# A change to a kernel

A Trainium2 kernel in Tile. Each change is traced through the code before it is run; then its result is given, and at the end why.

## The inputs

From the reference program:

~~~python
D_MODEL = 1024
BATCH = 1
SEQ = 512
DEPTH = 2
D_MIX = D_MODEL
D_SGU = D_MIX // 2
SGU_GROUPS = 4
SGU_GROUP_DIM = D_SGU // SGU_GROUPS
CHUNK = 128
D_ATTN = D_MIX - D_SGU
N_HEADS = 4
HEAD_DIM = D_ATTN // N_HEADS // 2
V_HEAD_DIM = 2 * HEAD_DIM
ROT_DIM = HEAD_DIM // 4
ROPE_THETA = 500000.0
Q_BLOCK = 128
D_FF = 2816
CONV_WIDTH = 3
EPS = 1e-6
D_IN = 2 * D_SGU + 3 * D_ATTN
kernel_name = "hybrid_sgu_diffattn_convffn"
_first_inputs = setup_inputs
_narrow_inputs = setup_inputs
~~~

The reference program's inputs, by name, type and shape:

~~~text
x: float32 [1, 512, 1024]
positions: int32 [1, 512]
attn_norm: float32 [2, 1024]
w_in: float32 [2, 1024, 2560]
sgu_v_norm: float32 [2, 512]
sgu_w_spatial: float32 [2, 4, 128, 128]
sgu_b_spatial: float32 [2, 4, 128]
lambda_q1: float32 [2, 64]
lambda_k1: float32 [2, 64]
lambda_q2: float32 [2, 64]
lambda_k2: float32 [2, 64]
subln_gain: float32 [2, 128]
w_out: float32 [2, 1024, 1024]
ffn_norm: float32 [2, 1024]
w_up: float32 [2, 1024, 5632]
conv_w: float32 [2, 3, 5632]
conv_b: float32 [2, 5632]
w_down: float32 [2, 2816, 1024]
final_norm: float32 [1024]
~~~

## The kernel

This version passes the check below.

~~~python
import math
from collections import deque
from contextlib import ExitStack
from functools import partial
import numpy as np
import concourse.bass as bass
import concourse.tile as tile
from concourse import mybir
from concourse._compat import with_exitstack
from concourse.masks import make_identity
F32 = mybir.dt.float32
F32R = mybir.dt.float32r
BF16 = mybir.dt.bfloat16
I32 = mybir.dt.int32
AF = mybir.ActivationFunctionType
ALU = mybir.AluOpType
PSUM = bass.MemoryType.PSUM
P = 128
S = 512
D = 1024
KD = D // P
NT = S // P
DEPTH = 2
D_SGU = 512
NG = 4
NH = 4
HD = 64
ROT = 16
HALF = ROT // 2
D_FF = 2816
NF = D_FF // P
EPS = 1e-6
THETA = 500000.0
FF_SPLIT = (12, 10)
HEAD_LATE = 6
MIX_AT = (9, 10, 12, 13)
NEG = -1e30
C_AN = 0
C_FN = C_AN + DEPTH * KD
C_LN = C_FN + DEPTH * KD
C_CW = C_LN + KD
C_CB = C_CW + DEPTH * 2 * NF * 3
C_SL = C_CB + DEPTH * 2 * NF
C_VN = C_SL + DEPTH
N_PAR = C_VN + DEPTH * NG
def _pieces():
    out, rest = [], 2.0 * math.pi
    for _ in range(4):
        e = math.floor(math.log2(rest))
        q = 2.0 ** (e - 11)
        c = math.floor(rest / q) * q
        out.append(c)
        rest -= c
    return out
TWO_PI = _pieces()
MAGIC = 1.5 * 2.0**23
@with_exitstack
def trunk(ctx: ExitStack, tc, a, out):
    nc = tc.nc
    pool = lambda name, bufs, **kw: ctx.enter_context(tc.tile_pool(name=name, bufs=bufs, **kw))
    cp = pool("cp", 1)
    wp = pool("wp", 3)
    sp = pool("sp", 43)
    ap_ = pool("ap", 2)
    tp = pool("tp", 12)
    sm = pool("sm", 6)
    lp = pool("lp", 1)
    ps_mm = pool("ps_mm", 4, space=PSUM)
    ps_sc = pool("ps_sc", 2, space=PSUM)
    ps_tr = pool("ps_tr", 2, space=PSUM)
    def slot(name):
        return sp.tile([P, S], F32R, tag="s", name=name)
    def fslot(name):
        return sp.tile([P, S], F32, tag="s", name=name)
    def tmp(name, n=S):
        return tp.tile([P, 514], F32, tag="t", name=name)[:, :n]
    def mm_bank(name):
        return ps_mm.tile([P, S], F32, tag="mm", name=name)
    def tr_bank(name):
        return ps_tr.tile([P, S], F32, tag="tr", name=name)
    pinned = [False]
    last = {}
    order = mybir.DependencyInfo(mybir.DependencyClass.NoSync, mybir.DependencyReason.DATA)
    def pin(i):
        if pinned[0]:
            i = i.ins
            if i.engine in last:
                tc.add_manual_dep(i, last[i.engine], order, reason="order")
            last[i.engine] = i.name
    class Ordered:
        def __init__(self, engine):
            self.engine = engine
        def __getattr__(self, op):
            return lambda *args, **kw: pin(getattr(self.engine, op)(*args, **kw))
    pe, act, dve, gps = Ordered(nc.tensor), Ordered(nc.scalar), Ordered(nc.vector), Ordered(nc.gpsimd)
    mm, transpose = pe.matmul, pe.transpose
    hT = [cp.tile([P, S], F32, tag=f"hT{m}", name=f"hT{m}") for m in range(KD)]
    par = cp.tile([P, N_PAR], F32, name="par")
    nc.scalar.dma_start(out=par[:, :C_CW], in_=a["par"][:, :C_CW])
    warm = cp.tile([P, 1], F32, name="warm")
    dve.memset(warm, 0.0)
    act.activation(warm, warm, AF.Sin)
    zeros = cp.tile([P, S], BF16, name="zeros")
    nc.vector.memset(zeros, 0.0)
    idle = mm_bank("idle")
    for i in range(9):
        mm(idle, zeros[:, :P], zeros, start=True, stop=True)
    specs = []
    for l in range(DEPTH):
        specs += [a["w_in"][l, c] for c in range(20)]
        specs += [a["w_out"][l, c] for c in range(8)]
        for half in range(2):
            lo = 0 if half == 0 else FF_SPLIT[0] // 2
            hi = lo + FF_SPLIT[half] // 2
            specs += [a["w_up"][l, c] for c in range(4 * lo, 4 * hi)]
            for c in range(4):
                w = a["w_dn%d" % half][l, c]
                specs += [w[:, k * 256 : min(k + 4, FF_SPLIT[half]) * 256] for k in range(0, FF_SPLIT[half], 4)]
    loaded = []
    AHEAD = 2
    def block(i):
        while len(loaded) <= min(i + AHEAD, len(specs) - 1):
            j = len(loaded)
            n = specs[j].shape[-1]
            if j >= len(specs) - 6:
                loaded.append(kept(j, n))
                continue
            raw = wp.tile([P, 1024], F32, tag="raw", name=f"raw{j}", bufs=2)[:, :n]
            h = wp.tile([P, 1024], F32R, tag="wh", name=f"wh{j}")[:, :n]
            lo = wp.tile([P, 1024], F32R, tag="wl", name=f"wl{j}")[:, :n]
            if j < KD // 4:
                for k in range(4):
                    m = 4 * j + k
                    c = slice(k * 256, (k + 1) * 256)
                    nc.sync.dma_start(out=hT[m], in_=a["xT"][m])
                    nc.sync.dma_start(out=raw[:, c], in_=specs[j][:, c])
                    if m < 2:
                        dve.tensor_copy(h[:, c], raw[:, c])
                    norm.scaled(m)
                    if m >= 2:
                        act.copy(h[:, c], raw[:, c])
                    dve.tensor_sub(lo[:, c], raw[:, c], h.bitcast(F32)[:, c])
                    if m < 4:
                        norm.squared(m, True)
            else:
                nc.sync.dma_start(out=raw, in_=specs[j])
                act.copy(h, raw)
                mixer = j % (len(specs) // DEPTH) < 28
                eng = gps if mixer and j > 2 or j % 3 == 1 else dve
                eng.tensor_sub(lo, raw, h.bitcast(F32))
            loaded.append((h, lo))
        return loaded[i]
    def kept(j, n):
        raw = wp.tile([P, 1024], F32, tag="raw", name=f"raw{j}", bufs=2)[:, :n]
        nc.sync.dma_start(out=raw, in_=specs[j])
        parts = []
        for o in range(0, n, S):
            h, lo = slot(f"wh{j}_{o}"), slot(f"wl{j}_{o}")
            r = raw[:, o : o + S]
            act.copy(h, r)
            (gps if (o // S + j) % 2 else dve).tensor_sub(lo, r, h.bitcast(F32))
            parts += [(h[:, c : c + 256], lo[:, c : c + 256]) for c in (0, 256)]
        return parts
    nxt = [0]
    def next_block():
        nxt[0] += 1
        return block(nxt[0] - 1)
    def feat_step(banks, x, w, col, first, last):
        (xh, xl), (h, lo) = x, w
        for j, b in enumerate(banks):
            c = slice(col + j * P, col + j * P + P)
            mm(b, h[:, c], xh, start=first, stop=False)
            mm(b, h[:, c], xl, start=False, stop=False)
            mm(b, lo[:, c], xh, start=False, stop=last)
    def feat_gemm(banks, xs):
        for k, x in enumerate(xs):
            if k % 4 == 0:
                w = next_block()
            feat_step(banks, x, w, k % 4 * 256, k == 0, k == len(xs) - 1)
            yield
    def tok_gemm(banks, xs):
        for k, (xh, xl) in enumerate(xs):
            if k % 4 == 0:
                h, lo = next_block()
            c = slice(k % 4 * 256, (k % 4 + 1) * 256)
            last = k == len(xs) - 1
            for t in range(NT):
                ts = slice(t * P, (t + 1) * P)
                o = banks[t // 2][:, t % 2 * 256 : t % 2 * 256 + 256]
                mm(o, xh[:, ts], h[:, c], start=k == 0 and t % 2 == 0, stop=False)
                mm(o, xh[:, ts], lo[:, c], start=False, stop=False)
                mm(o, xl[:, ts], h[:, c], start=False, stop=last and t % 2 == 1)
            yield
    def run(steps, n=None):
        for i, _ in enumerate(steps):
            if due:
                due.popleft()()
            if i + 1 == n:
                break
    due = deque()
    def nothing():
        pass
    def flush():
        while due:
            due.popleft()()
    ident = cp.tile([P, P], F32, name="ident")
    make_identity(nc, ident)
    mask = cp.tile([P, S], F32, name="mask")
    gps.memset(mask, 0.0)
    gps.affine_select(
        out=mask[:, S - P :], in_=mask[:, S - P :], compare_op=ALU.is_ge, fill=NEG,
        base=0, pattern=[[-1, P]], channel_multiplier=1,
    )
    CT = cp.tile([P, S], F32, name="CT")
    ST = cp.tile([P, S], F32, name="ST")
    wides = []
    def rotary_tables():
        W = NT * HALF
        posf = sm.tile([P, NT], F32, tag="posf", name="posf", bufs=1)
        v = nc.vector
        v.tensor_copy(posf, posi)
        T = lambda n: sm.tile([P, W], F32, tag=n, name=n, bufs=1)
        r = T("rr")
        v.tensor_tensor(
            out=r.rearrange("p (t f) -> p t f", f=HALF),
            in0=posf.unsqueeze(2).to_broadcast([P, NT, HALF]),
            in1=invf.unsqueeze(1).to_broadcast([P, NT, HALF]),
            op=ALU.mult,
        )
        def turns(name, unit):
            k = T(name)
            v.tensor_scalar(k, r, 1.0 / (2.0 * math.pi) / unit, MAGIC, op0=ALU.mult, op1=ALU.add)
            v.tensor_scalar(k, k, MAGIC, unit, op0=ALU.subtract, op1=ALU.mult)
            return k
        def less(k, c):
            v.scalar_tensor_tensor(r, k, -TWO_PI[c], r, op0=ALU.mult, op1=ALU.add)
        k1 = turns("k1", 2.0**24)
        less(k1, 0)
        less(k1, 1)
        k2 = turns("k2", 2.0**12)
        less(k2, 0)
        less(k1, 2)
        less(k2, 1)
        k3 = turns("k3", 1.0)
        less(k3, 0)
        less(k3, 1)
        less(k2, 2)
        less(k3, 2)
        less(k1, 3)
        less(k2, 3)
        v.tensor_scalar(r, r, math.pi, -math.pi, op0=ALU.min, op1=ALU.max)
        cs = T("cs")
        v.tensor_scalar(cs, r, -1.0, None, op0=ALU.mult)
        v.tensor_tensor(out=cs, in0=cs, in1=r, op=ALU.max)
        v.tensor_scalar(cs, cs, -1.0, math.pi / 2, op0=ALU.mult, op1=ALU.add)
        sn = T("sn")
        nc.scalar.activation(sn, r, AF.Sin)
        nc.scalar.activation(cs, cs, AF.Sin)
        for nm, src, dst, fill in (("c", cs, CT, 1.0), ("s", sn, ST, 0.0)):
            wide = tp.tile([P, 514], F32, tag="t", name=f"wide{nm}")[:, :S]
            nc.gpsimd.memset(wide, fill)
            w5 = wide.rearrange("p (t c x f) -> p t c x f", t=NT, c=2, f=HALF)
            s3 = src.rearrange("p (t f) -> p t f", f=HALF)
            for c in range(2):
                if nm == "c":
                    v.tensor_copy(w5[:, :, c, 0, :], s3)
                else:
                    v.tensor_scalar(w5[:, :, c, 0, :], s3, -1.0, None, op0=ALU.mult)
                v.tensor_copy(w5[:, :, c, 1, :], s3)
            wides.append((nm, wide, dst))
    def rotary_turn():
        for nm, wide, dst in wides:
            bank = tr_bank(f"rot{nm}")
            for t in range(NT):
                transpose(bank[:, t * P : (t + 1) * P], wide[:, t * P : (t + 1) * P], ident)
            dve.tensor_copy(dst, bank)
    SHUF = [(i + HALF if i < HALF else i - HALF if i < ROT else i) for i in range(32)]
    def rsqrt(x, n, name):
        y = sm.tile([P, n], F32, tag=f"rs{n}", name=name, bufs=4)
        t = sm.tile([P, n], F32, tag=f"rt{n}", name=f"{name}t", bufs=2)
        v = nc.vector
        v.tensor_scalar(y.bitcast(I32), x.bitcast(I32), -0.5, 1597463007.0, op0=ALU.mult, op1=ALU.add)
        v.tensor_scalar(x, x, -0.5, None, op0=ALU.mult)
        for _ in range(3):
            v.tensor_mul(t, x, y)
            v.tensor_mul(t, t, y)
            v.scalar_tensor_tensor(y, t, 1.5, y, op0=ALU.add, op1=ALU.mult)
        return y
    class Norm:
        def __init__(self, tag, gcol):
            self.tag, self.gcol = tag, gcol
            self.acc = lp.tile([P, S], F32, tag="acc", name=f"acc_{tag}", bufs=1)
            self.parts = []
        def feed(self, m):
            self.scaled(m)
            self.squared(m)
        def scaled(self, m):
            g = par[:, self.gcol + m : self.gcol + m + 1]
            h = slot(f"gh{m}_{self.tag}")
            lo = slot(f"gl{m}_{self.tag}")
            act.activation(h, hT[m], AF.Identity, scale=g)
            dve.scalar_tensor_tensor(lo, hT[m], g, h.bitcast(F32), op0=ALU.mult, op1=ALU.subtract)
            self.parts.append((h, lo))
        def squared(self, m, on_pool=False):
            sq = self.acc if m == 0 else tmp(f"sq{m}_{self.tag}")
            if on_pool:
                gps.tensor_mul(sq, hT[m], hT[m])
            else:
                act.activation(sq, hT[m], AF.Square)
            if m > 0:
                (dve if m == KD - 1 or m > 4 and self.tag == "a0" else gps).tensor_add(self.acc, self.acc, sq)
        def sums(self):
            bank = tr_bank(f"ss_{self.tag}")
            for t in range(NT):
                transpose(bank[:, t * P : (t + 1) * P], self.acc[:, t * P : (t + 1) * P], ident)
            ss = sm.tile([P, NT], F32, tag="ss", name=f"ss_{self.tag}", bufs=2)
            dve.reduce_sum(ss, bank.rearrange("p (t d) -> p t d", t=NT), axis=mybir.AxisListType.X)
            nc.vector.tensor_scalar(ss, ss, 1.0 / D, EPS, op0=ALU.mult, op1=ALU.add)
            self.rcol = rsqrt(ss, NT, f"rcol_{self.tag}")
        def rows(self):
            rb = tr_bank(f"sr_{self.tag}")
            for t in range(NT):
                transpose(
                    rb[:, t * P : (t + 1) * P], self.rcol[:, t : t + 1].to_broadcast([P, P]), ident
                )
            self.rstd = lp.tile([P, S], F32, tag="rstd", name=f"rstd_{self.tag}")
            nc.scalar.copy(self.rstd, rb)
    def split(name, src, eng=None):
        h, lo = slot(f"{name}h"), slot(f"{name}l")
        act.copy(h, src)
        (eng or dve).tensor_sub(lo, src, h.bitcast(F32))
        return h, lo
    posi = sm.tile([P, NT], I32, tag="posi", name="posi", bufs=1)
    nc.scalar.dma_start(out=posi, in_=a["pos"])
    invf = sm.tile([P, HALF], F32, tag="invf", name="invf", bufs=1)
    nc.scalar.dma_start(out=invf, in_=a["invf"].partition_broadcast(P))
    norm = Norm("a0", C_AN)
    pinned[0] = True
    block(0)
    for m in range(4, KD):
        norm.squared(m)
    rotary_tables()
    nc.sync.dma_start(out=par[:, C_CW:], in_=a["par"][:, C_CW:])
    for l in range(DEPTH):
        lam_init = 0.8 - 0.6 * float(np.exp(-0.3 * l))
        xs = norm.parts
        lamv = tmp(f"lamv{l}", 4 * HD).rearrange("p (v d) -> p v d", d=HD)
        nc.sync.dma_start(out=lamv, in_=a["lam"][l].rearrange("(v d) -> v d", d=HD).partition_broadcast(P))
        bsb = lp.tile([P, NG, P], F32, tag="bsb", name=f"bsb{l}")
        nc.sync.dma_start(out=bsb, in_=a["b_s"][l].partition_broadcast(P))
        wsp = tmp(f"wsp{l}").rearrange("p (g q) -> p g q", g=NG)
        nc.sync.dma_start(out=wsp, in_=a["w_sT"][l])
        def small():
            lpr = sm.tile([P, 2, HD], F32, tag="lpr", name=f"lpr{l}", bufs=1)
            dve.tensor_mul(lpr, lamv[:, 0::2, :], lamv[:, 1::2, :])
            lsum = sm.tile([P, 2], F32, tag="lsum", name=f"lsum{l}", bufs=1)
            dve.reduce_sum(lsum, lpr, axis=mybir.AxisListType.X)
            act.activation(lsum, lsum, AF.Exp)
            nlam = sm.tile([P, 1], F32, tag="nlam", name=f"nlam{l}", bufs=2)
            dve.tensor_sub(nlam, lsum[:, 1:2], lsum[:, 0:1])
            dve.tensor_scalar(nlam, nlam, -lam_init, None, op0=ALU.add)
            sgain = sm.tile([P, 1], F32, tag="sgain", name=f"sgain{l}", bufs=2)
            dve.tensor_scalar(sgain, par[:, C_SL + l : C_SL + l + 1], 1.0 - lam_init, None, op0=ALU.mult)
            return nlam, sgain
        ws_h = lp.tile([P, NG, P], F32R, tag="wsh", name=f"wsh{l}")
        ws_l = lp.tile([P, NG, P], F32R, tag="wsl", name=f"wsl{l}")
        def spatial():
            gps.affine_select(
                out=wsp, in_=wsp, compare_op=ALU.is_ge, fill=0.0, base=0,
                pattern=[[0, NG], [1, P]], channel_multiplier=-1,
            )
            act.copy(ws_h, wsp)
            gps.tensor_sub(ws_l, wsp, ws_h.bitcast(F32))
        qs, ks = [None] * NH, [None] * NH
        va = [lp.tile([P, NH, 2, P], F32R, tag=f"va{t}", name=f"va{t}_{l}") for t in range(NT)]
        scale = HD**-0.5
        def rope(banks, store, at, name):
            t1, sh = [None, None], [None, None]
            def turn(j):
                sh[j] = tmp(f"{name}{l}_{at + j}sh")
                dve.stream_shuffle(sh[j], banks[j], SHUF)
                t1[j] = tmp(f"{name}{l}_{at + j}t1")
                dve.tensor_mul(t1[j], banks[j], Cr)
                gps.tensor_mul(sh[j], sh[j], Sr)
                gps.tensor_add(t1[j], t1[j], sh[j])
            def part(j):
                store[at + j] = split(f"{name}{l}_{at + j}", t1[j])
            due.extend([partial(turn, 0), partial(turn, 1), partial(part, 0), partial(part, 1)])
        def queries(hp):
            banks = [mm_bank(f"q{2 * hp + j}_{l}") for j in range(2)]
            yield from feat_gemm(banks, xs)
            rope(banks, qs, 2 * hp, "q")
        def keys(hp):
            banks = [mm_bank(f"k{2 * hp + j}_{l}") for j in range(2)]
            yield from feat_gemm(banks, xs)
            rope(banks, ks, 2 * hp, "k")
        def values(hp):
            banks = [mm_bank(f"va{b}_{hp}_{l}") for b in range(2)]
            yield from tok_gemm(banks, xs)
            def view(t):
                src = banks[t // 2][:, t % 2 * 256 : t % 2 * 256 + 256].rearrange("p (h d) -> p h d", h=2)
                return src, va[t][:, 2 * hp : 2 * hp + 2], norm.rcol[:, t : t + 1]
            def high(t):
                src, dst, r = view(t)
                act.activation(dst[:, :, 0], src, AF.Identity, scale=r)
            def low(t):
                src, dst, r = view(t)
                dve.scalar_tensor_tensor(
                    dst[:, :, 1], src, r, dst.bitcast(F32)[:, :, 0], op0=ALU.mult, op1=ALU.subtract
                )
            due.extend([
                lambda: (high(0), high(1)), lambda: (low(0), low(1), high(2), high(3)), lambda: (low(2), low(3)),
            ])
        vg, us, ya, ys = [None] * 2, [None] * NG, [None] * NH, [None] * NG
        def gate_values(gp):
            banks = [mm_bank(f"vs{b}_{gp}_{l}") for b in range(2)]
            yield from tok_gemm(banks, xs)
            gs = sm.tile([P, 8], F32, tag="gs", name=f"gs{l}_{gp}", bufs=2)
            vts, sqs = [None] * 2, [None] * 2
            r = []
            def gelu(b):
                vts[b] = tmp(f"vs{l}_{gp}_{b}")
                for x in range(2):
                    c = slice(x * 256, x * 256 + 256)
                    t = 2 * b + x
                    act.activation(vts[b][:, c], banks[b][:, c], AF.Gelu_apprx_tanh, scale=norm.rcol[:, t : t + 1])
            def square(b):
                sqs[b] = tmp(f"vq{l}_{gp}_{b}")
                act.activation(sqs[b], vts[b], AF.Square)
            def sums():
                for b in range(2):
                    dve.reduce_sum(
                        gs[:, 4 * b : 4 * b + 4], sqs[b].rearrange("p (x d) -> p x d", d=P), axis=mybir.AxisListType.X
                    )
                nc.vector.tensor_scalar(gs, gs, 1.0 / P, EPS, op0=ALU.mult, op1=ALU.add)
                r.append(rsqrt(gs, 8, f"gr{l}_{gp}"))
            def normed(b):
                v3 = vts[b].rearrange("p (x d) -> p x d", d=P)
                rb = r[0][:, 4 * b : 4 * b + 4].unsqueeze(2).to_broadcast([P, 4, P])
                dve.tensor_tensor(out=v3, in0=v3, in1=rb, op=ALU.mult)
            def parts():
                vg[gp] = [split(f"vg{l}_{gp}_{b}", vts[b]) for b in range(2)]
            due.extend([
                partial(gelu, 0), partial(gelu, 1), lambda: (square(0), square(1)), sums, nothing, nothing,
                lambda: (normed(0), normed(1)), parts,
            ])
        def gates(c):
            banks = [mm_bank(f"u{2 * c + j}_{l}") for j in range(2)]
            yield from feat_gemm(banks, xs)
            def one(j):
                us[2 * c + j] = fslot(f"u{2 * c + j}_{l}")
                dve.tensor_mul(us[2 * c + j], banks[j], norm.rstd)
            due.extend([partial(one, 0), partial(one, 1)])
        def gelu(g):
            act.activation(us[g], us[g], AF.Gelu_apprx_tanh)
        def mix(g):
            bm = mm_bank(f"mx{l}_{g}")
            for t in range(NT):
                osl = bm[:, t * P : (t + 1) * P]
                vh, vl = vg[g // 2][t // 2]
                o = (t % 2 * 2 + g % 2) * P
                vsl = slice(o, o + P)
                mm(osl, vh[:, vsl], ws_h[:, g, :], start=True, stop=False)
                mm(osl, vh[:, vsl], ws_l[:, g, :], start=False, stop=False)
                mm(osl, vl[:, vsl], ws_h[:, g, :], start=False, stop=True)
            def biased():
                ys[g] = fslot(f"y{l}_{g}")
                dve.scalar_tensor_tensor(
                    ys[g].rearrange("p (c q) -> p c q", c=NT),
                    bm.rearrange("p (c q) -> p c q", c=NT),
                    par[:, C_VN + l * NG + g : C_VN + l * NG + g + 1],
                    bsb[:, g, :].unsqueeze(1).to_broadcast([P, NT, P]),
                    op0=ALU.mult, op1=ALU.add,
                )
            return biased
        def gated(g):
            dve.tensor_mul(ys[g], ys[g], us[g])
            ys[g] = split(f"ys{l}_{g}", ys[g])
        class Head:
            def __init__(self, h):
                self.o = tmp(f"o{l}_{h}")
                self.esum = sm.tile([P, 2, NT], F32, tag="esum", name=f"esum{l}_{h}")
                self.ssq = sm.tile([P, NT], F32, tag="ssq", name=f"ssq{l}_{h}")
        class Unit:
            def __init__(self, h, qt, head):
                self.h, self.qt, self.n, self.head = h, qt, (qt + 1) * P, head
                self.name = f"{l}_{h}_{qt}"
            def scores(self):
                (qh, ql), (kh, kl) = qs[self.h], ks[self.h]
                n = self.n
                qsl = slice(n - P, n)
                bk = [ps_sc.tile([P, S], F32, tag="sc", name=f"sc{self.name}_{c}") for c in range(2)]
                for x, y, st, en in ((qh, kh, True, False), (qh, kl, False, False), (ql, kh, False, True)):
                    for c in range(2):
                        rows = slice(c * HD, (c + 1) * HD)
                        mm(bk[c][:, :n], x[rows, qsl], y[rows, :n], start=st, stop=en)
                self.mn = sm.tile([P, 2], F32, tag="mn", name=f"mn{self.name}")
                self.p = [tmp(f"s{self.name}_{c}") for c in range(2)]
                for c in range(2):
                    dve.tensor_tensor_reduce(
                        out=self.p[c][:, :n], in0=bk[c][:, :n], in1=mask[:, S - n :], op0=ALU.add, op1=ALU.min,
                        scale=-scale, scalar=3e38, accum_out=self.mn[:, c : c + 1],
                    )
            def exps(self):
                n, qt = self.n, self.qt
                for c in range(2):
                    p = self.p[c][:, :n]
                    act.activation(
                        p, p, AF.Exp, bias=self.mn[:, c : c + 1], scale=-1.0,
                        accum_out=self.head.esum[:, c, qt : qt + 1],
                    )
            def difference(self):
                n, qt = self.n, self.qt
                e0, e1 = [self.head.esum[:, c, qt : qt + 1] for c in range(2)]
                p0, p1 = [self.p[c][:, :n] for c in range(2)]
                cf = sm.tile([P, 2], F32, tag="cf", name=f"cf{self.name}")
                nc.vector.reciprocal(cf[:, 0:1], e1)
                nc.vector.scalar_tensor_tensor(cf[:, 1:2], e0, cf[:, 0:1], nlam, op0=ALU.mult, op1=ALU.mult)
                dve.scalar_tensor_tensor(p0, p1, cf[:, 1:2], p0, op0=ALU.mult, op1=ALU.add)
            def turn(self):
                self.bt = tr_bank(f"at{self.name}")
                for kt in range(self.qt + 1):
                    ksl = slice(kt * P, (kt + 1) * P)
                    transpose(self.bt[:, ksl], self.p[0][:, ksl], ident)
            def high(self):
                n = self.n
                self.a = [ap_.tile([P, S], F32R, tag=f"aT{x}", name=f"aT{x}{self.name}") for x in "hl"]
                act.copy(self.a[0][:, :n], self.bt[:, :n])
            def low(self):
                n = self.n
                ah, al = self.a
                dve.tensor_sub(al[:, :n], self.bt[:, :n], ah.bitcast(F32)[:, :n])
            def values(self):
                ah, al = self.a
                qt = self.qt
                self.bo = tr_bank(f"av{self.name}")
                for kt in range(qt + 1):
                    ksl = slice(kt * P, (kt + 1) * P)
                    v = va[kt][:, self.h]
                    mm(self.bo[:, : 2 * P], ah[:, ksl], v.rearrange("p x d -> p (x d)"), start=kt == 0, stop=False)
                    mm(self.bo[:, :P], al[:, ksl], v[:, 0], start=False, stop=kt == qt)
                self.o = self.head.o[:, qt * P : (qt + 1) * P]
            def out(self):
                dve.reduce_sum(self.o, self.bo[:, : 2 * P].rearrange("p (x d) -> p d x", x=2), axis=mybir.AxisListType.X)
            def out_square(self):
                sq = sm.tile([P, P], F32, tag="osq", name=f"osq{self.name}", bufs=2)
                act.activation(sq, self.o, AF.Square, accum_out=self.head.ssq[:, self.qt : self.qt + 1])
            def out_rms(self):
                v, ssq = nc.vector, self.head.ssq
                r0 = sm.tile([P, NT], F32, tag="r0", name=f"r0{self.name}")
                v.reciprocal(r0, self.head.esum[:, 0])
                v.tensor_mul(ssq, ssq, r0)
                v.tensor_mul(ssq, ssq, r0)
                v.tensor_scalar(ssq, ssq, 1.0 / P, EPS, op0=ALU.mult, op1=ALU.add)
                self.r = rsqrt(ssq, NT, f"or{self.name}")
                v.tensor_mul(self.r, self.r, r0)
            def out_norm(self):
                o3 = self.head.o.rearrange("p (t d) -> p t d", t=NT)
                dve.tensor_tensor(out=o3, in0=o3, in1=self.r.unsqueeze(2).to_broadcast([P, NT, P]), op=ALU.mult)
            def out_turn(self):
                self.bt = (mm_bank if self.h < 2 else tr_bank)(f"ot{self.name}")
                for t in range(NT):
                    transpose(self.bt[:, t * P : (t + 1) * P], self.head.o[:, t * P : (t + 1) * P], ident)
            def out_high(self):
                yh, yl = ya[self.h] = slot(f"yah{self.name}"), slot(f"yal{self.name}")
                act.activation(yh, self.bt, AF.Identity, scale=sgain)
            def out_low(self):
                yh, yl = ya[self.h]
                dve.scalar_tensor_tensor(yl, self.bt, sgain, yh.bitcast(F32), op0=ALU.mult, op1=ALU.subtract)
        def products():
            yield from gate_values(0)
            yield from queries(0)
            yield from gate_values(1)
            yield from keys(0)
            yield from values(0)
            yield from queries(1)
            yield from keys(1)
            yield from values(1)
            yield from gates(0)
            yield from gates(1)
            yield from project()
        pairs = []
        def project():
            pairs.extend([mm_bank(f"wo{2 * c + j}_{l}") for j in range(2)] for c in range(2))
            for k0 in range(0, KD, 2):
                w = next_block()
                for c in range(2):
                    for k in (k0, k0 + 1):
                        x = [ya[0], ya[1], ya[2], ys[0], ys[1], ys[2], ys[3], ya[3]][k]
                        feat_step(pairs[c], x, w, (2 * c + k - k0) * 256, k == 0, k == KD - 1)
                        yield
        pinned[0] = True
        last.clear()
        steps = products()
        run(steps, 8)
        due.extend([nothing, nothing])
        run(steps, 2)
        norm.sums()
        run(steps, 3)
        norm.rows()
        run(steps, 2)
        if l == 0:
            rotary_turn()
        Cr, Sr = fslot(f"Cr{l}"), fslot(f"Sr{l}")
        dve.tensor_mul(Cr, CT, norm.rstd)
        dve.tensor_mul(Sr, ST, norm.rstd)
        run(steps, 13)
        spatial()
        run(steps, 12)
        nlam, sgain = small()
        todo = [(h, qt) for h in range(NH) for qt in range(NT)]
        units = []
        biased = []
        def at(i):
            return units[i] if 0 <= i < len(units) else None
        for i in range(len(todo) + 2):
            u0 = None
            u1, u2, u3 = at(i - 1), at(i - 2), at(i - 3)
            ot = at(i - HEAD_LATE)
            if ot and ot.qt < NT - 1:
                ot = None
            if ot:
                ot.out_turn()
                ot.out_high()
            if u3:
                u3.out()
            if biased:
                biased.pop()()
            if i < len(todo):
                h, qt = todo[i]
                if qt == 0:
                    head = Head(h)
                units.append(Unit(h, qt, head))
                u0 = units[i]
                u0.scores()
            if ot:
                ot.out_low()
            run(steps, 1)
            if u1:
                u1.turn()
            if u0:
                u0.exps()
            elif i == len(todo):
                gelu(0)
                gelu(1)
            if u3:
                u3.out_square()
                if u3.qt == NT - 1:
                    u3.out_rms()
            run(steps, 1)
            if u1:
                u1.high()
            if u0:
                u0.difference()
            if u1:
                u1.low()
            n3 = at(i - 4)
            if n3 and n3.qt == NT - 1:
                n3.out_norm()
            if u2:
                u2.values()
            if i in MIX_AT:
                biased.append(mix(MIX_AT.index(i)))
            if i < 8:
                run(steps, 1)
            if i == len(todo):
                gated(0)
                gelu(2)
                gelu(3)
        end = units[-1]
        end.out()
        run(steps, 1)
        gated(1)
        end.out_square()
        end.out_rms()
        run(steps, 2)
        gated(2)
        run(steps, 2)
        end.out_norm()
        gated(3)
        run(steps, 1)
        end.out_turn()
        end.out_high()
        end.out_low()
        run(steps)
        flush()
        mixed = [ya[0], ya[1], ya[2], ys[0], ys[1], ys[2], ys[3], ya[3]]
        norm = Norm(f"f{l}", C_FN + l * KD)
        def residual(c, banks):
            for j in range(2):
                m = 2 * c + j
                dve.tensor_add(hT[m], banks[j], hT[m])
                norm.feed(m)
        for c in range(2):
            residual(c, pairs[c])
        for c in range(2, 4):
            banks = [mm_bank(f"wo{2 * c + j}_{l}") for j in range(2)]
            run(feat_gemm(banks, mixed))
            residual(c, banks)
        pinned[0] = False
        xs = norm.parts
        def conv(bank, f, name):
            u = tmp(f"up_{name}", S + 2)
            gps.memset(u[:, 0:2], 0.0)
            dve.tensor_mul(u[:, 2:], bank, norm.rstd)
            w = lambda j: par[:, C_CW + (l * 2 * NF + f) * 3 + j :][:, 0:1]
            b = par[:, C_CB + l * 2 * NF + f :][:, 0:1]
            c = tmp(name)
            act.activation(c, u[:, 0:S], AF.Identity, scale=w(0), bias=b)
            for j in (1, 2):
                dve.scalar_tensor_tensor(c, u[:, j : j + S], w(j), c, op0=ALU.mult, op1=ALU.add)
            return c
        f0 = 0
        last_layer = l == DEPTH - 1
        for half in range(2):
            nf = FF_SPLIT[half]
            acts = []
            for pr in range(nf // 2):
                f = f0 + 2 * pr
                gb = [mm_bank(f"g{f + j}_{l}") for j in range(2)]
                steps = feat_gemm(gb, xs)
                vb = [mm_bank(f"v{f + j}_{l}") for j in range(2)]
                more = feat_gemm(vb, xs)
                if half == 0 and pr == 0:
                    run(steps, 6)
                    norm.sums()
                    run(steps)
                    run(more, 1)
                    norm.rows()
                run(steps)
                gs = []
                for j in range(2):
                    c = conv(gb[j], f + j, f"cg{l}_{f + j}")
                    act.activation(c, c, AF.Silu)
                    gs.append(c)
                run(more)
                for j in range(2):
                    c = conv(vb[j], NF + f + j, f"cv{l}_{f + j}")
                    dve.tensor_mul(c, c, gs[j])
                    acts.append(split(f"ac{l}_{f + j}", c, gps))
            f0 += nf
            if half == 1 and not last_layer:
                norm = Norm(f"a{l + 1}", C_AN + (l + 1) * KD)
            for c in range(2 if half == 1 and last_layer else 4):
                banks = [mm_bank(f"dn{half}_{2 * c + j}_{l}") for j in range(2)]
                run(feat_gemm(banks, acts))
                if half == 1 and last_layer:
                    block(len(specs) - (4 if c == 0 else 1))
                for j in range(2):
                    m = 2 * c + j
                    dve.tensor_add(hT[m], banks[j], hT[m])
                    if half == 1 and not last_layer:
                        norm.feed(m)
    H = S // 2
    gain = [par[:, C_LN + m : C_LN + m + 1] for m in range(KD)]
    acc = lp.tile([P, S], F32, tag="acc", name="acc_last")
    def squares(m, cs, n):
        x = hT[m][:, cs]
        sq = acc if m == 0 else tmp(f"sq{m}_{cs.start}", n)
        act.activation(sq, x, AF.Square)
        if m > 0:
            (dve if m > 5 else gps).tensor_add(acc[:, cs], acc[:, cs], sq)
        act.activation(x, x, AF.Identity, scale=gain[m])
    for m in range(4):
        squares(m, slice(0, S), S)
    def products(th, c, js, amid=None):
        cs = slice(th * H, th * H + H)
        bank = mm_bank(f"dl{th}_{c}_{js[0]}")
        outs = {j: bank[:, i * H : (i + 1) * H] for i, j in enumerate(js)}
        for k, (xh, xl) in enumerate(acts):
            if amid and k == 2:
                amid()
            xh, xl = xh[:, cs], xl[:, cs]
            last_k = k == len(acts) - 1
            for j in js:
                h, lo = [w[:, j * P : (j + 1) * P] for w in weights[c][k]]
                mm(outs[j], h, xh, start=k == 0 and j == js[0], stop=False)
                mm(outs[j], h, xl, start=False, stop=False)
                mm(outs[j], lo, xh, start=False, stop=last_k and j == js[-1])
        for j in js:
            m = 2 * c + j
            dve.tensor_add(hT[m][:, cs], outs[j], hT[m][:, cs])
            squares(m, cs, H)
    def columns(th):
        bank = tr_bank(f"ss_last{th}")
        for t in range(2):
            o = th * H + t * P
            transpose(bank[:, t * P : (t + 1) * P], acc[:, o : o + P], ident)
        ss = sm.tile([P, 2], F32, tag="ss2", name=f"ss_last{th}", bufs=2)
        t = sm.tile([P, 2], F32, tag="st2", name=f"st_last{th}", bufs=2)
        r = sm.tile([P, 2], F32, tag="sr2", name=f"rcol_last{th}", bufs=2)
        dve.reduce_sum(ss, bank[:, :H].rearrange("p (t d) -> p t d", t=2), axis=mybir.AxisListType.X)
        dve.tensor_scalar(ss, ss, 1.0 / D, EPS, op0=ALU.mult, op1=ALU.add)
        act.activation(r, ss, AF.Sqrt)
        xm = sm.tile([P, 2], F32, tag="sm2", name=f"sm_last{th}", bufs=2)
        dve.tensor_scalar(xm, ss, -0.5, None, op0=ALU.mult)
        dve.reciprocal(r, r)
        dve.tensor_mul(t, xm, r)
        dve.tensor_mul(t, t, r)
        dve.scalar_tensor_tensor(r, t, 1.5, r, op0=ALU.add, op1=ALU.mult)
        return r
    def result(th, r):
        cs = slice(th * H, th * H + H)
        bank, other = tr_bank(f"sr_last{th}"), mm_bank(f"sc_last{th}")
        for b in (other, bank):
            for t in range(2):
                transpose(b[:, t * P : (t + 1) * P], r[:, t : t + 1].to_broadcast([P, P]), ident)
        rstd = lp.tile([P, H], F32, tag="rstd", name=f"rstd_last{th}")
        act.copy(rstd, other[:, :H])
        for m in range(0, KD, 2):
            y = fslot(f"y{th}_{m}")
            for j in range(2):
                yj, x = y[:, j * H : (j + 1) * H], hT[m + j][:, cs]
                if (m + j) in (4, 6):
                    gps.tensor_mul(yj, x, rstd)
                else:
                    dve.tensor_mul(yj, x, bank[:, :H])
            nc.sync.dma_start(out=out[m : m + 2, :, cs].rearrange("m p s -> p m s"), in_=y.rearrange("p (m s) -> p m s", m=2))
    pinned[0] = True
    last.clear()
    act.activation(warm, hT[3][:, 0:1], AF.Square)
    act.activation(warm, warm, AF.Sqrt)
    weights = {}
    for c in (2, 3):
        weights[c] = [w for k in range(0, len(acts), 4) for w in next_block()]
        products(0, c, (0, 1))
    products(1, 2, (0, 1))
    r = []
    products(1, 3, (0,), lambda: r.append(columns(0)))
    products(1, 3, (1,), lambda: result(0, r[0]))
    result(1, columns(1))
def _block(w, c0, n, k0, nk):
    b = w[k0 * P : (k0 + nk) * P, c0 : c0 + n].reshape(nk, P, n)
    return b.transpose(1, 0, 2).reshape(P, nk * n)
def _feat(w, c0):
    return [_block(w, c0, 256, k, 4) for k in range(0, KD, 4)]
def _cols(v):
    return v.reshape(v.shape[0] // P, P, *v.shape[1:]).swapaxes(0, 1)
def _layout(i):
    w_in, w_up, w_dn, w_out = i["w_in"], i["w_up"], i["w_down"], i["w_out"]
    o_v, o_q, o_k, o_a = 512, 1024, 1536, 2048
    win, wup, wd0, wd1, wout = [], [], [], [], []
    n0, n1 = FF_SPLIT
    for l in range(DEPTH):
        w = w_in[l]
        win.append([b for c in (o_v, o_q, o_v + 256, o_k, o_a, o_q + 256, o_k + 256, o_a + 256, 0, 256) for b in _feat(w, c)])
        wo = w_out[l].reshape(KD, P, D)[[4, 5, 6, 0, 1, 2, 3, 7]].reshape(D, D)
        part = lambda c, k, n: _block(wo, 256 * c, 256, k, n)
        both = lambda k: np.concatenate([part(0, k, 2), part(1, k, 2)], axis=1)
        wout.append([both(k) for k in (0, 2, 4, 6)] + [b for c in (2, 3) for b in _feat(wo, 256 * c)])
        wup.append([b for c in range(NF // 2) for o in (0, D_FF) for b in _feat(w_up[l], o + 256 * c)])
        wd0.append([_block(w_dn[l], 256 * c, 256, 0, n0) for c in range(4)])
        wd1.append([_block(w_dn[l], 256 * c, 256, n0, n1) for c in range(4)])
    par = np.concatenate(
        [_cols(i["attn_norm"][l]) for l in range(DEPTH)]
        + [_cols(i["ffn_norm"][l]) for l in range(DEPTH)]
        + [_cols(i["final_norm"])]
        + [_cols(np.ascontiguousarray(i["conv_w"][l].T)).reshape(P, -1) for l in range(DEPTH)]
        + [_cols(i["conv_b"][l]) for l in range(DEPTH)]
        + [i["subln_gain"].T]
        + [_cols(i["sgu_v_norm"][l]) for l in range(DEPTH)],
        axis=1,
    )
    lam = np.stack([i["lambda_q1"], i["lambda_k1"], i["lambda_q2"], i["lambda_k2"]], axis=1)
    invf = (THETA ** (-np.arange(0, ROT, 2, dtype=np.float64) / ROT)).astype(np.float32)
    return {
        "xT": i["x"][0].T.reshape(KD, P, S),
        "pos": i["positions"][0].reshape(NT, P).T,
        "invf": invf,
        "par": par,
        "lam": lam.reshape(DEPTH, 4 * HD),
        "b_s": i["sgu_b_spatial"].reshape(DEPTH, NG * P),
        "w_sT": i["sgu_w_spatial"].transpose(0, 3, 1, 2),
        "w_in": np.array(win), "w_out": np.array(wout), "w_up": np.array(wup),
        "w_dn0": np.array(wd0), "w_dn1": np.array(wd1),
    }
def kernel(**inputs):
    import concourse.bacc as _bacc
    from concourse.bass_utils import run_bass_kernel_spmd as _run
    nc = _bacc.Bacc("TRN2", target_bir_lowering=False, num_devices=1)
    arrays, aps = {}, {}
    for name, v in _layout({k: np.asarray(v) for k, v in inputs.items()}).items():
        v = np.ascontiguousarray(v)
        arrays[f"in_{name}"] = v
        aps[name] = nc.dram_tensor(f"in_{name}", v.shape, mybir.dt.from_np(v.dtype), kind="ExternalInput").ap()
    out = nc.dram_tensor("out_0", (KD, P, S), F32, kind="ExternalOutput").ap()
    with tile.TileContext(nc) as tc:
        trunk(tc, aps, out)
    r = _run(nc, [arrays], core_ids=[0])
    got = np.asarray(r.results[0]["out_0"])
    return np.ascontiguousarray(got.reshape(D, S).T).reshape(1, S, D)
~~~

## The check

Each version is built for the chip and then run in the instruction-level simulator with its race detector on. The run must end, and the outputs must be finite and agree with the reference within bounds. A version can fail by a data race, a semaphore race, a deadlock, NaN or inf, wrong values, a read of memory that it has not written, or a refusal by the build. The simulator fills memory that was never written with NaN and refuses most reads of bytes that still belong to an earlier tile. Tile gives a tile its slot at its first write; tiles of one tag take their slots in the order in which the code first writes them, while other ready work may be reordered; a deadlock over slots is found when the kernel is built. The race detector takes semaphore waits and drains, with what follows from them, as order. Queue order serves between TensorE's matmuls and transposes, except in the row-tile case below; on another engine it does not order a compute instruction's write after an earlier compute instruction's read, whatever the distance. It also counts as data races, when nothing orders them, two engines on one PSUM bank and 32-partition quadrant, reads included; two matmuls from different row tiles of one tiling mode into one bank and quadrant; and two Pool instructions in which different Q7 cores both read or both write the same 16 partitions, the cores being counted from each operand's start partition. A wait on an engine's compute instruction covers its earlier compute instructions. Most reads of SBUF or PSUM bytes last written under another tensor's name are refused, padding included.

## Change 1, to the kernel above

~~~diff
--- before.py
+++ after.py
@@ -60,7 +60,7 @@
     pool = lambda name, bufs, **kw: ctx.enter_context(tc.tile_pool(name=name, bufs=bufs, **kw))
     cp = pool("cp", 1)
     wp = pool("wp", 3)
-    sp = pool("sp", 43)
+    sp = pool("sp", 39)
     ap_ = pool("ap", 2)
     tp = pool("tp", 12)
     sm = pool("sm", 6)
~~~

### Trace

1. The diff has one hunk. `sp = pool("sp", 43)` becomes `sp = pool("sp", 39)`. It alters the slot count of SBUF tag `"s"`, used by `slot(...)` (F32R) and `fslot(...)` (F32), each [128, 512] of 4 bytes, or 2048 bytes per partition. No semaphore, PSUM bank, shape or index is named.

2. Space: four slots fewer is 4 × 2048 = 8192 bytes per partition less. Usage shrinks, so no sum is needed.

3. Does the mixer still fit? Norm parts `xs` are 8 × 2 = 16. `vg` is 2 × 2 × 2 = 8. `Cr`, `Sr` are 2. Before the unit loop the runs total 8+2+3+2+13+12 = 40 steps, so `qs[0..1]` and `ks[0..1]` are due: 4 tiles each, 8. Total 34.

4. First trips, i = 0..3: three steps each. `queries(1)` spans steps 40-47; its `part` calls come at steps 50 and 51, in i = 3, after `u0.scores()` of head 0's last unit. Even with head 0's four tiles still held the count is 34 + 4 = 38, inside 39. `keys(1)` writes its parts at steps 58 and 59 (i = 6), after the last `turn` has read `Cr` and `Sr`. Head 0 is finished, so the count is 16 + 8 + 12 = 36.

5. Middle and late trips: at i = 9 head 1's four are free and `ya[0]` takes two, giving 34. At i = 10 `ys[0]` gives 35, then `mix(1)` frees `vg[0]`. At i = 12 head 2 is free and `us[0]`, `us[1]` arrive, about 30. At i = 16 `xs` has been read by the last step of `gates(1)`. The mixer closes below 39.

6. Does the join to the FFN fit? `mixed` holds 8 pairs, 16 tiles, and the new `Norm(f"f{l}")` writes 12 more (m = 0..5) while `feat_gemm(banks, mixed)` still reads the first group. That is 28, which closes.

7. FFN of layer 0, half 0: `xs = norm.parts` is 16 tiles. `FF_SPLIT[0]` is 12, so `pr` runs 0..5 and each trip appends two results of `acts.append(split(f"ac{l}_{f + j}", c, gps))`, or four tiles. After pr = 0: 16 + 4 = 20. After pr = 2: 28. After pr = 4: 36. In pr = 5 the first split makes 38, and the second writes `h` as number 39 and `lo` as number 40.

8. Can one of the 39 be released before that `lo`? The `xs` tiles are read again in half 1 by `steps = feat_gemm(gb, xs)` and `more = feat_gemm(vb, xs)`, for all k = 0..7, high and low. None can be released before half 1's up products. The acts tiles 0..10 and the `h` of 11 are read by `run(feat_gemm(banks, acts))` for c = 0..3, so none is free before the c = 3 product has read it.

9. Could unpinned scheduling (`pinned[0] = False`) run those readers early? PSUM tag `"mm"` has four banks, first written in code order. The c = 0 pair can start with k = 0, but its k = 11 step does `mm(b, h[:, c], xl, ...)` with the missing `lo`. The c = 1 pair takes the other two banks and stops there too. The c = 2 and c = 3 banks, and after them half 1's `gb` and `vb`, need a bank whose release follows `dve.tensor_add(hT[m], banks[j], hT[m])`, which follows the stalled k = 11. So c = 3 cannot read the acts and half 1 cannot read `xs`. The cycle is complete: `lo` waits for a slot, every slot waits for a product, and every product behind it waits for `lo`.

10. Against the old constant: 40 live tiles fit 43 slots, which agrees with the passing version.

11. Remaining place: in the last layer, half 1's acts are 10 × 2 = 20. `kept` handles six blocks of 1024, 1024 and 512 columns twice: (2+2+1) × 2 × 2 = 20 tiles. This also reaches 40, but later than layer 0's FFN.

12. Forecast: the 40-tile demand in layer 0's half 0 depends on no schedule, since all 40 must be live together for the down products before half 1. Slot deadlocks are found at build, ahead of any value, and no race or uninitialised read comes first. The forecast is a deadlock over tag `"s"`.

Verdict before the run: it deadlocks (chance of passing: 2 in 100).

### Result

The version deadlocked.

~~~text
DeadlockException: Deadlock detected!
Tile ac0_11l_3423 (needed by I-3425, InstTensorTensor from kernel.py::94) is waiting for a slot of tag 's' of pool 'sp' (bufs=39); all of that tag's slots are held by ac0_0h_2590, ac0_0l_2591, ac0_10h_3410, ac0_10l_3411, ac0_11h_3422, ac0_1h_2602, ac0_1l_2603, ac0_2h_2754, ac0_2l_2755, ac0_3h_2766, ac0_3l_2767, ac0_4h_2918, ac0_4l_2919, ac0_5h_2930, ac0_5l_2931, ac0_6h_3082, ac0_6l_3083, ac0_7h_3094, ac0_7l_3095, ac0_8h_3246, ac0_8l_3247, ac0_9h_3258, ac0_9l_3259, gh0_f0_2229, gh1_f0_2235, gh2_f0_2243, gh3_f0_2251, gh4_f0_2321, gh5_f0_2329, gh6_f0_2399, gh7_f0_2407, gl0_f0_2230, gl1_f0_2236, g [cut]
Tile wh59_3583 (needed by I-3586, InstTensorCopy from kernel.py::94) is waiting for a slot of tag 'wh' of pool 'wp' (bufs=3); all of that tag's slots are held by wh54_3429, wh57_3523, wh58_3553.
Tile raw61_3646 (needed by I-3649, InstDMACopy from kernel.py::146) is waiting for a slot of tag 'raw' of pool 'wp' (bufs=2); all of that tag's slots are held by raw59_3582, raw60_3616.
Tile dn0_4_0_3614 (needed by I-3622, InstMatmult from kernel.py::94) is waiting for a slot of tag 'mm' of pool 'ps_mm' (bufs=4); all of that tag's slots are held by dn0_0_0_3426, dn0_1_0_3427, dn0_2_0_3520, dn0_3_0_3521.
If the tiles on a line above must be live at the same time, raise bufs= for their tag or give some of them another tag.
  line 887, in kernel: with tile.TileContext(nc) as tc:
~~~

## Trying a fix

Steps 7 to 9 found this: `ac0_11l_3423` is the fortieth live tile of tag `"s"` against `bufs=39`, and `dn0_4_0_3614` waits behind it. Step 11 names the second peak of 40. One more slot cures both, keeping three of the four saved.

~~~diff
--- before.py
+++ after.py
@@ -61,5 +61,5 @@
     cp = pool("cp", 1)
     wp = pool("wp", 3)
-    sp = pool("sp", 39)
+    sp = pool("sp", 40)
     ap_ = pool("ap", 2)
     tp = pool("tp", 12)
~~~

With 40 slots, 16 norm tiles and 24 activation tiles are live together, so the down products can finish. In code order the mixer peaks at 38 or below, the join at 28, half 1 at 32, and the last layer at 20 + 20 = 40. The result tiles `y` follow the release of `weights[2]`. Space is 6144 bytes per partition below the passing version. The risk is zero slack at both peaks; a miscounted tile would deadlock again. Chance of passing: 95 in 100.

The patched version passed the check.

The run confirms that the build orders every instruction with 40 slots and that the outputs pass; it does not show how many slots were live at any point, and the patched version was not run on a chip. The patch cures the fault and gives up one of the four slots saved. Layer 1's half 0 makes the same 40-tile demand as layer 0's, and the same line covers it.

## Why change 1 failed

The deciding rule is that a tile waits for a slot until the readers and writers of a tile holding one are done. That a tile waits while all slots of its tag are held comes from the message; the count of 40 comes from the code. Before the change, 43 slots held those 40 tiles with three to spare. The lines on `wh59` and `raw61` are likely consequences: weight prefetch stalls once the products stop.

On a chip. The build stops while the instructions are being ordered, so no program exists and nothing reaches a chip.

The trace in hindsight. The forecast was right, by the real cause. Steps 7 to 9 decided it, and they hold. The build with 39 slots stopped in the FFN of layer 0, so step 11's 20 + 20 = 40 in the last layer was not reached there. The patched version has the same demand, and its 40 slots cover it with none to spare.

To carry over. When a change lowers `bufs` for a shared tag, count the tiles that must be live together in every phase, including inputs kept for a later loop trip. Where the count passes `bufs`, check whether a reader able to free a slot can run before the missing tile is written; if none can, the build deadlocks.
